# A change to a kernel

A Trainium2 kernel in raw Bass. Each change is traced through the code before it is run; then its result is given, and at the end why.

## The inputs

From the reference program:

~~~python
D_MODEL = 1024
BATCH = 1
SEQ = 256
DEPTH = 1
DEC_BATCH = 8
DEC_SEQ = 1
PAST_LEN = 1024
PAGE_SIZE = 128
GDN_HEADS = 8
GDN_DK = 128
GDN_DV = 128
CONV_WIDTH = 4
GDN_CHUNK = 64
GDN_QK_W = GDN_HEADS * GDN_DK
GDN_V_W = GDN_HEADS * GDN_DV
CONV_DIM = 2 * GDN_QK_W + GDN_V_W
MLA_HEADS = 8
Q_LORA = 512
KV_LORA = 512
QK_NOPE = 128
QK_ROPE = 64
V_HEAD = 128
MLA_V_W = MLA_HEADS * V_HEAD
ROPE_THETA = 10000.0
Q_BLOCK = 128
ATTN_SCALE = (QK_NOPE + QK_ROPE) ** -0.5
N_EXPERTS = 32
TOP_K = 4
D_EXPERT = 1024
SWIGLU_LIMIT = 7.0
SWIGLU_ALPHA = 1.702
EXPERT_BLOCK = 128
NORM_EPS = 1e-6
IN_SIZES = (CONV_DIM, GDN_V_W, GDN_HEADS, GDN_HEADS, Q_LORA, KV_LORA, QK_ROPE, D_MODEL, D_MODEL)
IN_COLS = CONV_DIM + GDN_V_W + 2 * GDN_HEADS + Q_LORA + KV_LORA + QK_ROPE + 2 * D_MODEL
kernel_name = 'hybrid_gdn_mla_moe_adaln_step'
~~~

The reference program's inputs, by name, type and shape:

~~~text
x_prompt: float32 [1, 256, 1024]
x_sample: float32 [8, 1, 1024]
c_prompt: float32 [1, 1024]
c_sample: float32 [8, 1024]
cache_kv: float32 [1, 80, 128, 512]
cache_pe: float32 [1, 80, 128, 64]
state_ssm: float32 [1, 8, 8, 128, 128]
state_conv: float32 [1, 8, 3, 3072]
page_table: int32 [8, 8]
norm_mix_w: float32 [1, 1024]
norm_ffn_w: float32 [1, 1024]
w_ada: float32 [1, 1024, 6144]
b_ada: float32 [1, 6144]
w_in: float32 [1, 1024, 7248]
conv_w: float32 [1, 3072, 4]
A_log: float32 [1, 8]
dt_bias: float32 [1, 8]
gdn_norm_w: float32 [1, 128]
w_o_gdn: float32 [1, 1024, 1024]
q_norm_w: float32 [1, 512]
kv_norm_w: float32 [1, 512]
w_uq: float32 [1, 512, 1536]
w_uk: float32 [1, 8, 512, 128]
w_uv: float32 [1, 8, 512, 128]
w_o_mla: float32 [1, 1024, 1024]
w_out: float32 [1, 1024, 1024]
w_router: float32 [1, 1024, 32]
b_router: float32 [1, 32]
w_gu: float32 [1, 32, 1024, 2048]
b_gu: float32 [1, 32, 2048]
w_dn: float32 [1, 32, 1024, 1024]
b_dn: float32 [1, 32, 1024]
w_ada_final: float32 [1024, 2048]
b_ada_final: float32 [2048]
norm_final_w: float32 [1024]
~~~

## The kernel

This version passes the check below. Parts that the changes do not touch are left out, as marked.

~~~python
from contextlib import ExitStack
import numpy as np
import concourse.bass as bass
from concourse import mybir
F32 = mybir.dt.float32
I32 = mybir.dt.int32
ALU = mybir.AluOpType
ACT = mybir.ActivationFunctionType
AX = mybir.AxisListType.X
P = 128
D = 1024
KD = D // P
NPR = 256
NSA = 8
T = NPR + NSA
H = 8
CONVT = 3 * H
RING = 6
CH = 4096
PAGES = 8
NPHYS = 80
LORA = 4
ROPE = 64
SCALE = (128 + 64) ** -0.5
EPS = 1e-6
NEG = -1e30
NE = 32
SLOT = 64
NJ = 48
NJ1 = NJ + 1
LEVELS = 7
C_ID, C_ONE, C_U, C_STR, C_PERM = 0, 128, 256, 384, 512
C_LEV = 640
C_COS = C_LEV + LEVELS * P
C_SIN = C_COS + T
C_NEG = C_SIN + T
C_IOTA = C_NEG + 384
C_J = C_IOTA + SLOT
C_J64 = C_J + NJ1
C_E = C_J64 + NJ1
C_B8 = C_E + 1
C_EPS = C_B8 + 64
NCONST = C_EPS + 1
S_NMIX, S_NFFN, S_NFIN = 0, 8, 16
S_NQ, S_NKV, S_NGDN = 24, 28, 32
S_BADA = 33
S_ALOG = S_BADA + 64
S_DT = S_ALOG + 8
S_BR = S_DT + 8
S_CW = S_BR + NE
S_WSM = S_CW + CONVT * 4
WSM = 16 + 128 + 32
S_CT = S_WSM + KD * WSM
NSMALL = S_CT + KD * 9
ADA, FIN, QKV, SSM, ZZ, CQ, CKV, UQN, UQR, UK, UV, UKT, KVS = 0, 12, 16, 22, 24, 26, 27, 28, 29, 30, 31, 32, 33
UV2 = KVS + 2 * NSA
OG, GA, OM, GB, WO = UV2 + 1, UV2 + 3, UV2 + 5, UV2 + 7, UV2 + 9
NCH = WO + 2
assert NCH % RING == 0
def build_program(nc, t):
    ctx = ExitStack()
    with ctx:
        def sb(name, shape, dt=F32):
            return ctx.enter_context(nc.sbuf_tensor(name, shape, dt))
        def sem(name):
            return ctx.enter_context(nc.semaphore(name))
        ring = [sb(f"ring{i}", [P, CH]) for i in range(RING)]
        con = sb("con_sb", [P, NCONST])
# ... lines 69 to 72 left out
        regA = sb("regA", [P, CONVT * T])
        regB = sb("regB", [P, H, T])
        samp = regB[:, 0:3, :].rearrange("p a b -> p (a b)")[:, 0:CONVT * 32].rearrange("p (m j b) -> p m j b", m=CONVT, j=4)
        regC = sb("regC", [P, 10240])
        pages_sb = sb("pages_sb", [1, NSA * PAGES], I32)
        bank = [ctx.enter_context(nc.psum_tensor(f"bank{i}", [P, 512], F32)) for i in range(8)]
        ident = con[:, C_ID:C_ID + P]
        ones = con[:, C_ONE:C_ONE + P]
        upto = con[:, C_U:C_U + P]
        before = con[:, C_STR:C_STR + P]
# ... lines 83 to 91 left out
        def cut(reg, at, *shape):
            n = 1
            for s in shape:
                n *= s
            v = reg[:, at:at + n]
            if len(shape) == 2:
                v = v.rearrange("p (a b) -> p a b", b=shape[1])
            if len(shape) == 3:
                v = v.rearrange("p (a b c) -> p a b c", b=shape[1], c=shape[2])
            return v
# ... lines 102 to 111 left out
        AT = cut(regC, 0, 2, G4)
# ... lines 113 to 117 left out
        VB = cut(regC, 6144, 2, G4)
        KBG = cut(regC, 7168, 2, G4)
# ... lines 120 to 149 left out
        yB = cut(regA, 2112, KD, T)
        gsig = cut(regC, mlat, 2, T)
        h2tok = cut(regC, 0, 3, KD, P)
        biases = cut(regC, 8100, NE * 24)
        acc = regB
        yout = cut(regC, 0, KD, T)
        a0 = 0
# ... lines 157 to 170 left out
        rr = cut(regA, 1706, 3, NJ1)
        gg = cut(regA, 1853, 3, NJ1)
        self_ = cut(regA, 2000, 3, SLOT)
        selg = cut(regA, 2192, 3, SLOT)
        selT = cut(regA, 2384, T)
        hg = cut(regA, 2648, KD, SLOT)
        gmn = cut(regA, 3160, 2, 4, SLOT)
        upc = cut(regA, 3672, 2, 4, SLOT)
        sgm = cut(regA, 4184, 2, 4, SLOT)
        actT = cut(regA, 4696, KD, SLOT)
        yTs = cut(regA, 5208, KD, SLOT)
        ytok = cut(regC, 7000, D)
        items = sb("items", [1, 64], I32)
        msq2 = cut(regC, 4000, KD, T)
        mrs2 = cut(regC, 6200, T)
# ... lines 186 to 195 left out
        slot_in = [sem(f"slot_in{i}") for i in range(RING)]
# ... lines 197 to 219 left out
        def stage(name):
            if name not in names:
                names[name] = sem(name)
            return names[name]
# ... lines 224 to 255 left out
        moe_base = list(count)
        def weights(pe, n):
            pe.wait_ge(slot_in[n % RING], arrive[n])
            return ring[n % RING][:, :].rearrange("p (k c) -> p k c", c=512)
        pe_mm = nc.tensor.matmul
        def chunk_k(n, m, k):
            return ring[n % RING][:, k * 512 + m * P:k * 512 + (m + 1) * P]
        moe_read = sem("moe_read")
        gu_half = sem("gu_half")
        sel_new = sem("sel_new")
        selg_new = sem("selg_new")
        gathered = sem("gathered")
        hg_ready = sem("hg_ready")
        selT_turned = sem("selT_turned")
        selT_copied = sem("selT_copied")
        gmin_ready = sem("gmin_ready")
        sig_ready = sem("sig_ready")
        act_ready = sem("act_ready")
        yT_ready = sem("yT_ready")
        y_turned = sem("y_turned")
        ytok_copied = sem("ytok_copied")
        scattered = sem("scattered")
        acc_added = sem("acc_added")
        moe_line = sem("moe_line")
        wgu = t["w_gu"].rearrange("e (p k) n -> e p (k n)", p=P)
        wdn = t["w_dn"].rearrange("e (m p) n -> e p m n", p=P)
        tok_tiles = ((0, P), (1, P), (2, NSA))
        def number_of_items(eng):
            eng.wait_ge(stage("items_ready"), 1)
            return eng.value_load(items[0:1, 0:1], min_val=1, max_val=NJ)
        def moe_loads(sp):
            sp.dma_start(biases[:, :], t["biases"]).then_inc(stage("biases_in"), 16)
            K = number_of_items(sp)
            def load(c, e):
                if c < 4:
                    src = wgu[bass.ds(e, 1), :, CH * c:CH * (c + 1)].rearrange("a p n -> p (a n)")
                    sp.dma_start(ring[c][:, :], src).then_inc(slot_in[c], 16)
                else:
                    src = wdn[bass.ds(e, 1), :, 4 * (c - 4):4 * (c - 3), :].rearrange("a p m n -> p (a m) n")
                    sp.dma_start(ring[c][:, :].rearrange("p (m n) -> p m n", m=4), src).then_inc(slot_in[c], 16)
            e0 = sp.value_load(items[0:1, 1:2], min_val=0, max_val=NE - 1)
            for c in range(RING):
                sp.wait_ge(*used[NCH - RING + c])
                load(c, e0)
            with sp.Fori(1, NJ) as j:
                with sp.If(j < K):
                    e = sp.value_load(items[0:1, bass.ds(j + 1, 1)], min_val=0, max_val=NE - 1)
                    for c in range(RING):
                        sp.wait_ge(moe_read, j * 6 + (c - 5))
                        load(c, e)
        def moe_tensor(pe):
            K = number_of_items(pe)
            def gather(n):
                pe.wait_ge(sel_new, n)
                for k in range(KD):
                    for i, r in tok_tiles:
                        mm = pe_mm(bank[2][:, SLOT * k:SLOT * (k + 1)], lhsT=h2tok[0:r, i, k, :], rhs=self_[0:r, i, :],
                                   start=(i == 0), stop=(i == 2))
                mm.then_inc(gathered, 1)
            pe.wait_ge(stage("rg_copied"), 1)
            gather(1)
            with pe.Fori(0, NJ) as j:
                with pe.If(j < K):
                    pe.wait_ge(hg_ready, j + 1)
                    for c in range(4):
                        pe.wait_ge(slot_in[c], j * 16 + (moe_base[c] + 16))
                        for half in range(2):
                            for kk in range(2):
                                for f in range(8):
                                    m = 4 * half + f % 4 + 8 * (f // 4)
                                    mm = pe_mm(bank[half][:, SLOT * f:SLOT * (f + 1)],
                                               lhsT=ring[c][:, 2048 * kk + P * m:2048 * kk + P * (m + 1)],
                                               rhs=hg[:, 2 * c + kk, :], start=(c == 0 and kk == 0 and f == 0),
                                               stop=(c == 3 and kk == 1 and f == 7), skip_group_check=True)
                            if c == 3 and half == 0:
                                mm.then_inc(gu_half, 1)
                        mm.then_inc(moe_read, 1)
                    gather(j + 2)
                    pe.wait_ge(selg_new, j + 1)
                    pe.wait_ge(acc_added, j * KD + 1)
                    for i, r in tok_tiles:
                        mm = pe_mm(bank[6][0:SLOT, P * i:P * i + r], lhsT=selg[0:r, i, :], rhs=ident[0:r, 0:r], start=True, stop=True)
                    mm.then_inc(selT_turned, 1)
                    for c in range(4, 6):
                        pe.wait_ge(slot_in[c], j * 16 + (moe_base[c] + 16))
                        pe.wait_ge(act_ready, j * 2 + (c - 3))
                        for m in range(4):
                            for d in range(KD):
                                mm = pe_mm(bank[3][:, SLOT * d:SLOT * (d + 1)], lhsT=ring[c][:, D * m + P * d:D * m + P * (d + 1)],
                                           rhs=actT[:, 4 * (c - 4) + m, :], start=(c == 4 and m == 0 and d == 0),
                                           stop=(c == 5 and m == 3 and d == 7), skip_group_check=True)
                        mm.then_inc(moe_read, 1)
                    pe.wait_ge(yT_ready, j + 1)
                    for d in range(KD):
                        mm = pe_mm(bank[4 + d // 4][0:SLOT, P * (d % 4):P * (d % 4 + 1)], lhsT=yTs[:, d, :], rhs=ident, start=True, stop=True)
                    mm.then_inc(y_turned, 1)
                    pe.wait_ge(ytok_copied, j + 1)
                    pe.wait_ge(selT_copied, j + 1)
                    for d in range(KD):
                        if d >= 2:
                            pe.wait_ge(acc_added, j * KD + d)
                        pe_mm(bank[6 + d % 2][:, 0:T], lhsT=ytok[0:SLOT, P * d:P * (d + 1)], rhs=selT[0:SLOT, :],
                              start=True, stop=True).then_inc(scattered, 1)
        def moe_scalar(act):
            A = nc.scalar.activation
            K = number_of_items(act)
            act.wait_ge(gathered, 1)
            A(hg[:, :, :], bank[2][:, :].rearrange("p (k s) -> p k s", k=KD), ACT.Copy).then_inc(hg_ready, 1)
            with act.Fori(0, NJ) as j:
                with act.If(j < K):
                    for x in range(2):
                        act.wait_ge(gmin_ready, j * 2 + (x + 1))
                        A(sgm[:, x, :, :], gmn[:, x, :, :], ACT.Sigmoid, scale=1.702).then_inc(sig_ready, 1)
                    act.wait_ge(gathered, j + 2)
                    A(hg[:, :, :], bank[2][:, :].rearrange("p (k s) -> p k s", k=KD), ACT.Copy).then_inc(hg_ready, 1)
                    act.wait_ge(selT_turned, j + 1)
                    A(selT[0:SLOT, :], bank[6][0:SLOT, 0:T], ACT.Copy).then_inc(selT_copied, 1)
                    act.wait_ge(y_turned, j + 1)
                    A(ytok[0:SLOT, 0:512], bank[4][0:SLOT, :], ACT.Copy)
                    A(ytok[0:SLOT, 512:1024], bank[5][0:SLOT, :], ACT.Copy).then_inc(ytok_copied, 1)
        LINKS = 8
        def moe_vector(dve, link):
            V = nc.vector
            K = number_of_items(dve)
            iota = con[:, C_IOTA:C_IOTA + SLOT]
            dve.wait_ge(stage("biases_in"), 16)
            dve.wait_ge(acc_added, 1)
            def choose(col):
                for i, r in tok_tiles:
                    ins = V.tensor_scalar(self_[0:r, i, :], iota[0:r, :], rr[0:r, i, col], None, ALU.is_equal)
                return ins
            choose(slice(0, 1)).then_inc(sel_new, 1)
            with dve.Fori(0, NJ) as j:
                with dve.If(j < K):
                    e = dve.value_load(items[0:1, bass.ds(j + 1, 1)], min_val=0, max_val=NE - 1)
                    n = [0]
                    def after(ins):
                        n[0] += 1
                        ins.then_inc(moe_line, 1)
                        dve.wait_ge(moe_line, j * LINKS + n[0])
                    def bias(c0, w):
                        return biases[:, bass.ds(e * 24 + c0, w)].unsqueeze(2).to_broadcast([P, w, SLOT])
                    dve.wait_ge(gathered, j + 1)
                    choose(bass.ds(j + 1, 1)).then_inc(sel_new, 1)
                    for i, r in tok_tiles:
                        ins = V.tensor_scalar(selg[0:r, i, :], iota[0:r, :], rr[0:r, i, bass.ds(j, 1)],
                                              gg[0:r, i, bass.ds(j, 1)], ALU.is_equal, ALU.mult)
                    ins.then_inc(selg_new, 1)
                    for x in range(2):
                        if x == 0:
                            dve.wait_ge(gu_half, j + 1)
                        else:
                            dve.wait_ge(moe_read, j * 6 + 4)
                        gu = bank[x][:, :].rearrange("p (f s) -> p f s", f=8)
                        after(V.tensor_tensor(gmn[:, x, :, :], gu[:, 0:4, :], bias(4 * x, 4), ALU.add))
                        V.tensor_scalar(gmn[:, x, :, :], gmn[:, x, :, :], 7.0, None, ALU.min).then_inc(gmin_ready, 1)
                        after(V.tensor_tensor(upc[:, x, :, :], gu[:, 4:8, :], bias(8 + 4 * x, 4), ALU.add))
                        after(V.tensor_scalar(upc[:, x, :, :], upc[:, x, :, :], 7.0, -7.0, ALU.min, ALU.max))
                        after(V.scalar_tensor_tensor(upc[:, x, :, :], upc[:, x, :, :], 1.0, gmn[:, x, :, :], ALU.add, ALU.mult))
                        dve.wait_ge(sig_ready, j * 2 + (x + 1))
                        V.tensor_tensor(actT[:, 4 * x:4 * x + 4, :], upc[:, x, :, :], sgm[:, x, :, :], ALU.mult).then_inc(act_ready, 1)
                    dve.wait_ge(moe_read, j * 6 + 6)
                    V.tensor_tensor(yTs[:, :, :], bank[3][:, :].rearrange("p (d s) -> p d s", d=KD), bias(16, 8), ALU.add).then_inc(yT_ready, 1)
                    for d in range(KD):
                        dve.wait_ge(scattered, j * KD + (d + 1))
                        V.tensor_tensor(acc[:, d, :], acc[:, d, :], bank[6 + d % 2][:, 0:T], ALU.add).then_inc(acc_added, 1)
                    assert n[0] == LINKS
            dve.wait_ge(acc_added, K * KD + 1)
        ssm_view = [ring[(SSM + i) % RING][:, :].rearrange("p (h b v) -> p h b v", h=4, b=NSA) for i in range(2)]
        @block.sync
        def _(sp):
            sp.dma_start(small[:, :], t["small"]).then_inc(inputs_in, 16)
            sp.dma_start(xT[:, :, :], t["xT"]).then_inc(inputs_in, 16)
            sp.dma_start(con[:, :], t["con"]).then_inc(inputs_in, 16)
            sp.dma_start(samp[:, :, :, :], t["convT"]).then_inc(inputs_in, 16)
            sp.dma_start(pages_sb[:, :], t["pages"]).then_inc(stage("pages_in"), 16)
            for n in range(NCH):
                if n >= RING:
                    sp.wait_ge(*used[n - RING])
                dst = ring[n % RING]
                if KVS <= n < UV2:
                    b, what = (n - KVS) // 2, (n - KVS) % 2
                    if n == KVS:
                        sp.wait_ge(stage("pages_in"), 16)
                    src = t["kvT"] if what == 0 else t["kv"]
                    if what == 0:
                        if b >= 2:
                            sp.wait_ge(stage("st_ready"), b - 1)
                        else:
                            sp.wait_ge(stage("oss_ready"), 1)
                            sp.wait_ge(stage("ssmp_stored"), 16)
                    with sp.Fori(0, PAGES) as pg:
                        phys = sp.value_load(pages_sb[0:1, bass.ds(pg + b * PAGES, 1)], min_val=0, max_val=NPHYS - 1)
                        sp.dma_start(dst[:, bass.ds(pg * 512, 512)],
                                     src[bass.ds(phys, 1), :, :].rearrange("a p c -> p (a c)")
                                     ).then_inc(slot_in[n % RING], 16)
                        if what == 0:
                            sp.dma_start(peT[b % 2][0:ROPE, bass.ds(pg * P, P)],
                                         t["peT"][bass.ds(phys, 1), :, :].rearrange("a p c -> p (a c)")
                                         ).then_inc(stage(f"pe_in{b % 2}"), 16)
                elif n == UQR:
                    sp.dma_start(dst[:, 0:2048], t["wpre"][wp_index(n), :, 0:2048]).then_inc(slot_in[n % RING], 16)
                elif SSM <= n < SSM + 2:
                    sp.dma_start(dst[:, :], t["ssm"][n - SSM, :, :]).then_inc(slot_in[n % RING], 16)
                else:
                    sp.dma_start(dst[:, :], t["wpre"][wp_index(n), :, :]).then_inc(slot_in[n % RING], 16)
            moe_loads(sp)
        @block.tensor
        def _(pe):
            def sum_squares(out, sq, k):
                for i in range(k):
                    mm = pe_mm(out, lhsT=ones, rhs=sq(i), start=(i == 0), stop=(i == k - 1))
                return mm
# ... lines 469 to 506 left out
            for c in range(2):
# ... lines 508 to 557 left out
                for g in range(2):
                    pe.wait_ge(stage("x_done"), (c + 1) * 2 * LEVELS if g == 1 else (c + 1) * 2 * LEVELS - 1)
                    for i in range(4):
                        s = slice(i * P, (i + 1) * P)
# ... lines 562 to 592 left out
            for h in range(H):
                if h % 4 == 0:
                    pe.wait_ge(slot_in[(SSM + h // 4) % RING], arrive[SSM + h // 4])
                for b in range(NSA):
                    mm = pe_mm(bank[3][:, h * NSA + b:h * NSA + b + 1], lhsT=ssm_view[h // 4][:, h % 4, b, :],
# ... lines 598 to 653 left out
            for m in range(12):
                n = UQN if m < 8 else UQR
                pe.wait_ge(slot_in[n % RING], arrive[n])
                if m >= 4:
                    pe.wait_ge(stage("q_evac"), m - 3)
                W = 1024 if m < 8 else 512
# ... lines 660 to 669 left out
            pe.wait_ge(stage("lat_normed"), 2)
            pe.wait_ge(slot_in[UK % RING], arrive[UK])
            wk = ring[UK % RING][:, :].rearrange("p (c h n) -> p c h n", c=LORA, h=H)
            for h in range(H):
                pe.wait_ge(stage("kn_evac"), h - 3) if h >= 4 else pe.wait_ge(stage("q_evac"), 12)
                for k in range(LORA):
                    mm = pe_mm(bank[4 + h % 4][:, 0:NPR], lhsT=wk[:, k, h, :], rhs=latT[:, k, 0:NPR], start=(k == 0), stop=(k == LORA - 1))
                mm.then_inc(stage("kn_ready"), 1)
            pe.wait_ge(slot_in[UV % RING], arrive[UV])
            wv = ring[UV % RING][:, :].rearrange("p (c n) -> p c n", c=LORA)
            pe.wait_ge(stage("q_turned"), 4)
# ... lines 681 to 687 left out
            for h in range(H + 1):
                if h < H:
# ... lines 690 to 695 left out
                    pe_mm(s[:, P:384], lhsT=qnT[:, h, P:NPR], rhs=knT[:, h, :], start=True, stop=False)
                    pe_mm(s[:, P:384], lhsT=qpeT[half, h // 2, P:NPR], rhs=kpeT[half, 0:NPR], start=False, stop=True).then_inc(stage("pa_scores"), 1)
                if h >= 1:
                    j = h - 1
# ... lines 700 to 704 left out
                    pe.transpose(w[:, P:256], mp[j % 2][:, P:256], ident)
                    pe.transpose(w[:, 256:384], mp[j % 2][:, 256:384], ident).then_inc(stage("pa_turned"), 1)
                    pe.wait_ge(stage("pa_pcopied"), j + 1)
                    if j >= 2:
# ... lines 709 to 848 left out
        def _(act):
            line = [0]
            def link(ins):
                line[0] += 1
                ins.then_inc(act_line, 1)
                act.wait_ge(act_line, line[0])
            A = nc.scalar.activation
            act.wait_ge(inputs_in, 64)
            A(hT[:, :, :], xT[:, :, :], ACT.Square).then_inc(sq_ready, 1)
            def root(out, sums, scale):
                return A(out, sums, ACT.Sqrt, scale=scale, bias=con[:, C_EPS:C_EPS + 1])
# ... lines 860 to 1054 left out
        def _(dve):
            line = [0]
            V = nc.vector
            def link(ins):
                line[0] += 1
                ins.then_inc(dve_line, 1)
                dve.wait_ge(dve_line, line[0])
            def norm_mod(r, x, out, sc, sh, nw, rs, A9):
                link(V.scalar_tensor_tensor(A9, mod[:, sc:sc + KD, :], 1.0,
                                            small[:, nw:nw + KD].unsqueeze(2).to_broadcast([P, KD, 9]), ALU.add, ALU.mult))
                dve.wait_ge(root_ready, (1, 28, 29)[r])
                link(V.reciprocal(rs, rs))
                link(V.tensor_tensor(out, x, rs.unsqueeze(1).to_broadcast([P, KD, T]), ALU.mult))
                for k in range(KD):
                    link(V.tensor_scalar(out[:, k, 0:NPR], out[:, k, 0:NPR], A9[:, k, 0:1], mod[:, sh + k, 0:1], ALU.mult, ALU.add))
                link(V.tensor_tensor(out[:, :, NPR:T], out[:, :, NPR:T], A9[:, :, 1:9], ALU.mult))
                V.tensor_tensor(out[:, :, NPR:T], out[:, :, NPR:T], mod[:, sh:sh + KD, 1:9], ALU.add).then_inc(h_ready, 1)
                dve.wait_ge(h_ready, r + 1)
# ... lines 1073 to 1141 left out
                    def heads(v):
                        return v.rearrange("p (h t) -> p h t", h=4)
                    def col(v):
                        return v.unsqueeze(2).to_broadcast([P, 4, P])
                    def row(v):
                        return v.unsqueeze(1).to_broadcast([P, 4, P])
# ... lines 1148 to 1199 left out
            V.tensor_tensor(bgm[0:NSA, 1, :].rearrange("p (h b) -> p h b", h=H), eye8,
                            g_tok[0:NSA, 2, :].unsqueeze(2).to_broadcast([NSA, H, NSA]), ALU.mult).then_inc(stage("bgm_ready"), 1)
            dve.wait_ge(stage("sample_products"), 3)
            dve.wait_ge(stage("kts_copied"), 1)
# ... lines 1204 to 1208 left out
            def spread(h):
                if h >= 2:
                    dve.wait_ge(stage("outer"), h - 1)
                V.tensor_tensor(vnm[0:NSA, h % 2, :].rearrange("p (b v) -> p b v", b=NSA),
                                bank[h // 4][0:NSA, (h % 4) * P:(h % 4 + 1) * P].unsqueeze(1).to_broadcast([NSA, NSA, P]),
                                ident[0:NSA, 0:NSA].unsqueeze(2).to_broadcast([NSA, NSA, P]), ALU.mult).then_inc(stage("vnm_ready"), 1)
            spread(0)
            for h in range(H):
                if h + 1 < H:
                    spread(h + 1)
                S = ssm_view[h // 4][:, h % 4, :, :]
# ... lines 1220 to 1233 left out
            def rotate(x, turned):
                link(V.tensor_tensor(rot[:, :], turned, sinT, ALU.mult))
                link(V.tensor_tensor(x, x, cosT, ALU.mult))
                return V.tensor_tensor(x, x, rot[:, :], ALU.add)
            dve.wait_ge(stage("kpe_turned"), 1)
            rotate(kpeT[:, :], bank[1][:, 0:T]).then_inc(stage("kpe_rot"), 1)
            for w in range(2):
                dve.wait_ge(root_ready, 26 + w)
                link(V.reciprocal(mrs[:, w, :], mrs[:, w, :]))
                for i in range(LORA):
# ... lines 1244 to 1248 left out
                    else:
                        ins.then_inc(stage("lat_normed"), 1)
            dve.wait_ge(stage("kpe_rot"), 1)
            for i in range(4):
# ... lines 1253 to 1255 left out
            def normalise(j):
                dve.wait_ge(stage("pa_exp"), j + 1)
                st = mstat[:, j % 2, :]
                link(V.reciprocal(st[:, 6:8], st[:, 4:6]))
                link(V.tensor_scalar(mp[j % 2][:, 0:P], mp[j % 2][:, 0:P], st[:, 6:7], None, ALU.mult))
                V.tensor_scalar(mp[j % 2][:, P:384], mp[j % 2][:, P:384], st[:, 7:8], None, ALU.mult).then_inc(stage("pa_probs"), 1)
            for h in range(H + 1):
                if h < H:
# ... lines 1264 to 1268 left out
                    link(V.tensor_reduce(st[:, 1:2], msc[h % 2][:, P:384], AX, ALU.max))
                    V.tensor_scalar(st[:, 2:4], st[:, 0:2], -SCALE, None, ALU.mult).then_inc(stage("pa_max"), 1)
                if h >= 1:
                    normalise(h - 1)
            for b in range(NSA):
# ... lines 1274 to 1278 left out
                S = ps_[b % 2]
# ... lines 1280 to 1284 left out
                link(V.tensor_reduce(st[:, 0:1], S[0:NSA, :], AX, ALU.max))
                V.tensor_scalar(st[:, 1:2], st[:, 0:1], -SCALE, None, ALU.mult).then_inc(stage("s_max"), 1)
                dve.wait_ge(stage("s_exp"), b + 1)
                link(V.reciprocal(st[:, 3:4], st[:, 2:3]))
                V.tensor_scalar(S[0:NSA, :], S[0:NSA, :], st[:, 3:4], None, ALU.mult).then_inc(stage("p_ready"), 1)
            dve.wait_ge(stage("out_evac"), 8)
            for i in range(16):
# ... lines 1292 to 1317 left out
            for i in range(3):
                link(V.max(v8[:, i, :], lg[:, i, :]))
            V.tensor_scalar(rst[:, 0, :], v8[:, :, 0], -1.0, None, ALU.mult).then_inc(stage("v8_ready"), 1)
            fourth = v8[:, :, 3:4].to_broadcast([P, 3, NE])
            link(V.tensor_tensor(sel[:, :, :], lg[:, :, :], fourth, ALU.is_gt))
# ... lines 1323 to 1336 left out
            link(V.reciprocal(rst[:, 3, :], rst[:, 2, :]))
            V.tensor_tensor(gate[:, :, :], ex[:, :, :], rst[:, 3, :].unsqueeze(2).to_broadcast([P, 3, NE]), ALU.mult).then_inc(stage("sel_ready"), 1)
            dve.wait_ge(stage("route"), 1)
            link(V.tensor_copy(cntc[0:NE, 4:5], bank[7][0:NE, 0:1]))
            link(V.tensor_scalar(cntc[0:NE, 0:1], cntc[0:NE, 4:5], 0.0, None, ALU.is_gt))
            for i in range(1, 5):
# ... lines 1343 to 1345 left out
                else:
                    ins.then_inc(stage("blocks"), 1)
            dve.wait_ge(stage("blocks"), 1)
            dve.wait_ge(stage("route"), 2)
# ... lines 1350 to 1359 left out
            link(V.tensor_copy(items[0:1, 1:1 + NJ1], bank[7][0:1, 8:8 + NJ1]))
            V.tensor_copy(items[0:1, 0:1], bank[7][0:1, 2:3]).then_inc(stage("items_ready"), 1)
            dve.wait_ge(stage("route"), 4)
            for i, n in ((0, P), (1, P), (2, NSA)):
# ... lines 1364 to 1367 left out
                else:
                    ins.then_inc(stage("rg_copied"), 1)
            dve.wait_ge(stage("rg_copied"), 1)
            dve.wait_ge(stage("items_ready"), 1)
# ... lines 1372 to 1374 left out
            link(V.tensor_tensor(acc[:, :, NPR:T], acc[:, :, NPR:T], mod[:, 40:48, 1:9], ALU.mult))
            V.tensor_tensor(xT[:, :, NPR:T], xT[:, :, NPR:T], acc[:, :, NPR:T], ALU.add).then_inc(stage("x2_ready"), 1)
            norm_mod(2, xT[:, :, :], yout[:, :, :], 56, 48, S_NFIN, mrs2[:, :], modA2[:, :, :])
        @block.gpsimd
        def _(pool):
            pool.wait_ge(h_ready, 1)
            pool.wait_ge(silu_done, CONVT + 1)
            pool.wait_ge(proj_evac, CONVT)
            pool.dma_start(t["o_convp"], convp[:, :, :]).then_inc(stored, 16)
            pool.dma_start(t["o_convs"], samp[:, :, :, :]).then_inc(stored, 16)
            pool.wait_ge(stage("gd_out"), 4)
            pool.dma_start(t["o_ssmp"], Sst[:, :, :]).then_inc(stage("ssmp_stored"), 16)
            for i in range(2):
                pool.wait_ge(stage("snew"), 4 * i + 4)
                pool.wait_ge(stage("oss_ready"), 1)
                pool.dma_start(t["o_ssms"][i, :, :], ring[(SSM + i) % RING][:, :]).then_inc(stage(f"ssm_stored{i}"), 16)
            pool.wait_ge(stage("kpe_rot"), 1)
            pool.dma_start(t["o_kpe"], kpeT[0:ROPE, :]).then_inc(stored, 16)
            pool.wait_ge(stage("lat_normed"), 2)
            pool.dma_start(t["o_lat"], latT[:, :, :]).then_inc(stored, 16)
            pool.wait_ge(stage("out_ready"), 8)
            nc.gpsimd.memset(acc[:, :, :], 0.0).then_inc(acc_added, 1)
            pool.wait_ge(h_ready, 3)
            pool.dma_start(t["o_y"], yout[:, :, :]).then_inc(stored, 16)
            pool.wait_ge(stored, 80)
            pool.wait_ge(stage("ssm_stored0"), 16)
            pool.wait_ge(stage("ssm_stored1"), 16)
            pool.wait_ge(stage("ssmp_stored"), 16)
Q0, Z0, B0, CQ0, CKV0, KPE0, GA0, GB0 = 0, 3072, 4096, 4112, 4624, 5136, 5200, 6224
def wp_index(n):
    if n < SSM:
        return n
    if n < KVS:
        return n - 2
    return n - 2 - 2 * NSA
def lay_out(i):
    f = np.float32
    def cols(w, c0, n):
        w = w[:, c0:c0 + 512 * n].reshape(-1, P, n, 512)
        return w.transpose(2, 1, 0, 3).reshape(n, P, -1)
    def vec(v):
        return v.reshape(-1, P).T
    w_in = i["w_in"][0]
    w_uq = i["w_uq"][0].reshape(LORA, P, H, 192)
    half = np.zeros((P, 2048), f)
# ... lines 1420 to 1432 left out
    con = np.zeros((P, NCONST), f)
# ... lines 1434 to 1452 left out
    con[:, C_J64:C_J64 + NJ1] = SLOT * np.arange(NJ1) + 1
    con[:, C_E] = n
    con[:, C_EPS] = EPS
    con[:, C_B8:C_B8 + 64] = np.where(np.eye(8) > 0, 0, NEG).reshape(64)
    small = np.empty((P, NSMALL), f)
    small[:, S_NMIX:S_NMIX + 8] = vec(i["norm_mix_w"])
    small[:, S_NFFN:S_NFFN + 8] = vec(i["norm_ffn_w"])
# ... lines 1460 to 1476 left out
    kv = i["cache_kv"][0]
    return {
        "small": small,
        "biases": np.concatenate([i["b_gu"][0].reshape(NE, 16, P), i["b_dn"][0].reshape(NE, 8, P)],
                                 1).transpose(2, 0, 1).reshape(P, -1),
        "con": con,
        "xT": x.T.reshape(KD, P, T).transpose(1, 0, 2),
        "convT": conv,
# ... lines 1485 to 1493 left out
OUTS = {
# ... lines 1495 to 1497 left out
def kernel(**inputs):
# ... lines 1499 to 1502 left out
    t = {k: nc.dram_tensor(k, v.shape, mybir.dt.from_np(v.dtype), kind="ExternalInput").ap() for k, v in arrays.items()}
    for k, shape in OUTS.items():
        t[k] = nc.dram_tensor(k, shape, F32, kind="ExternalOutput").ap()
    build_program(nc, t)
    r = run_bass_kernel_spmd(nc, [arrays], core_ids=[0]).results[0]
    def rows(v):
        return v.transpose(2, 1, 0).reshape(v.shape[2], -1)
# ... lines 1510 to 1518 left out
~~~

## The check

Each version is built for the chip and then run in the instruction-level simulator with its race detector on. The run must end, and the outputs must be finite and agree with the reference within bounds. A version can fail by a data race, a semaphore race, a deadlock, NaN or inf, wrong values, a read of memory that it has not written, or a refusal by the build. The simulator fills memory that was never written with NaN and refuses most reads of bytes that still belong to an earlier tile. The race detector takes semaphore waits and drains, with what follows from them, as order. Queue order serves between TensorE's matmuls and transposes, except in the row-tile case below; on another engine it does not order a compute instruction's write after an earlier compute instruction's read, whatever the distance. It also counts as data races, when nothing orders them, two engines on one PSUM bank and 32-partition quadrant, reads included; two matmuls from different row tiles of one tiling mode into one bank and quadrant; and two Pool instructions in which different Q7 cores both read or both write the same 16 partitions, the cores being counted from each operand's start partition. A wait on an engine's compute instruction covers its earlier compute instructions. Most reads of SBUF or PSUM bytes last written under another tensor's name are refused, padding included.

## Change 1, to the kernel above

~~~diff
--- before.py
+++ after.py
@@ -40,7 +40,8 @@
 C_E = C_J64 + NJ1
 C_B8 = C_E + 1
 C_EPS = C_B8 + 64
-NCONST = C_EPS + 1
+C_TWO = C_EPS + 1
+NCONST = C_TWO + P
 S_NMIX, S_NFFN, S_NFIN = 0, 8, 16
 S_NQ, S_NKV, S_NGDN = 24, 28, 32
 S_BADA = 33
@@ -75,7 +76,8 @@
         samp = regB[:, 0:3, :].rearrange("p a b -> p (a b)")[:, 0:CONVT * 32].rearrange("p (m j b) -> p m j b", m=CONVT, j=4)
         regC = sb("regC", [P, 10240])
         pages_sb = sb("pages_sb", [1, NSA * PAGES], I32)
-        bank = [ctx.enter_context(nc.psum_tensor(f"bank{i}", [P, 512], F32)) for i in range(8)]
+        banks = ctx.enter_context(nc.psum_tensor("banks", [P, 8, 512], F32))
+        bank = [banks[:, i, :] for i in range(8)]
         ident = con[:, C_ID:C_ID + P]
         ones = con[:, C_ONE:C_ONE + P]
         upto = con[:, C_U:C_U + P]
@@ -150,7 +152,6 @@
         yB = cut(regA, 2112, KD, T)
         gsig = cut(regC, mlat, 2, T)
         h2tok = cut(regC, 0, 3, KD, P)
-        biases = cut(regC, 8100, NE * 24)
         acc = regB
         yout = cut(regC, 0, KD, T)
         a0 = 0
@@ -171,15 +172,17 @@
         rr = cut(regA, 1706, 3, NJ1)
         gg = cut(regA, 1853, 3, NJ1)
         self_ = cut(regA, 2000, 3, SLOT)
-        selg = cut(regA, 2192, 3, SLOT)
-        selT = cut(regA, 2384, T)
-        hg = cut(regA, 2648, KD, SLOT)
-        gmn = cut(regA, 3160, 2, 4, SLOT)
-        upc = cut(regA, 3672, 2, 4, SLOT)
-        sgm = cut(regA, 4184, 2, 4, SLOT)
-        actT = cut(regA, 4696, KD, SLOT)
-        yTs = cut(regA, 5208, KD, SLOT)
-        ytok = cut(regC, 7000, D)
+        selg = cut(regA, 2192, 3, 2, SLOT)
+        selT = cut(regA, 2576, T)
+        gtok = cut(regA, 2840, 512)
+        hg = cut(regA, 3352, 4, P)
+        gmn = cut(regA, 3864, 512)
+        upc = cut(regA, 4376, 512)
+        sgm = cut(regA, 4888, 512)
+        act_ = cut(regA, 5400, 512)
+        actT = cut(regC, 7000, 4, P)
+        ytok = cut(regC, 7512, 512)
+        brow = cut(regC, 8100, 3 * 512)
         items = sb("items", [1, 64], I32)
         msq2 = cut(regC, 4000, KD, T)
         mrs2 = cut(regC, 6200, T)
@@ -261,30 +264,34 @@
         def chunk_k(n, m, k):
             return ring[n % RING][:, k * 512 + m * P:k * 512 + (m + 1) * P]
         moe_read = sem("moe_read")
-        gu_half = sem("gu_half")
+        gu_ready = sem("gu_ready")
         sel_new = sem("sel_new")
         selg_new = sem("selg_new")
         gathered = sem("gathered")
+        gtok_copied = sem("gtok_copied")
+        g_turned = sem("g_turned")
         hg_ready = sem("hg_ready")
         selT_turned = sem("selT_turned")
         selT_copied = sem("selT_copied")
         gmin_ready = sem("gmin_ready")
         sig_ready = sem("sig_ready")
         act_ready = sem("act_ready")
-        yT_ready = sem("yT_ready")
-        y_turned = sem("y_turned")
+        a_turned = sem("a_turned")
+        actT_ready = sem("actT_ready")
         ytok_copied = sem("ytok_copied")
         scattered = sem("scattered")
         acc_added = sem("acc_added")
         moe_line = sem("moe_line")
+        brow_in = sem("brow_in")
         wgu = t["w_gu"].rearrange("e (p k) n -> e p (k n)", p=P)
         wdn = t["w_dn"].rearrange("e (m p) n -> e p m n", p=P)
         tok_tiles = ((0, P), (1, P), (2, NSA))
+        HALF = D // 2
+        both = con[0:2, C_TWO:C_TWO + P]
         def number_of_items(eng):
             eng.wait_ge(stage("items_ready"), 1)
             return eng.value_load(items[0:1, 0:1], min_val=1, max_val=NJ)
         def moe_loads(sp):
-            sp.dma_start(biases[:, :], t["biases"]).then_inc(stage("biases_in"), 16)
             K = number_of_items(sp)
             def load(c, e):
                 if c < 4:
@@ -293,134 +300,163 @@
                 else:
                     src = wdn[bass.ds(e, 1), :, 4 * (c - 4):4 * (c - 3), :].rearrange("a p m n -> p (a m) n")
                     sp.dma_start(ring[c][:, :].rearrange("p (m n) -> p m n", m=4), src).then_inc(slot_in[c], 16)
+            def load_bias(e):
+                sp.dma_start(brow[0:2, :], t["biases"][bass.ds(e, 1), :, :].rearrange("a h n -> h (a n)")).then_inc(brow_in, 16)
             e0 = sp.value_load(items[0:1, 1:2], min_val=0, max_val=NE - 1)
             for c in range(RING):
                 sp.wait_ge(*used[NCH - RING + c])
                 load(c, e0)
+            load_bias(e0)
             with sp.Fori(1, NJ) as j:
                 with sp.If(j < K):
                     e = sp.value_load(items[0:1, bass.ds(j + 1, 1)], min_val=0, max_val=NE - 1)
                     for c in range(RING):
                         sp.wait_ge(moe_read, j * 6 + (c - 5))
                         load(c, e)
+                    load_bias(e)
         def moe_tensor(pe):
             K = number_of_items(pe)
             def gather(n):
                 pe.wait_ge(sel_new, n)
-                for k in range(KD):
-                    for i, r in tok_tiles:
-                        mm = pe_mm(bank[2][:, SLOT * k:SLOT * (k + 1)], lhsT=h2tok[0:r, i, k, :], rhs=self_[0:r, i, :],
-                                   start=(i == 0), stop=(i == 2))
+                for i, r in tok_tiles:
+                    for y in range(2):
+                        mm = pe_mm(bank[2][SLOT * y:SLOT * (y + 1), :], lhsT=self_[0:r, i, :],
+                                   rhs=h2tok[0:r, i, 4 * y:4 * y + 4, :].rearrange("p k c -> p (k c)"),
+                                   start=(i == 0), stop=(i == 2), skip_group_check=True)
                 mm.then_inc(gathered, 1)
+            def turn_gathered(n):
+                pe.wait_ge(gtok_copied, n)
+                for q in range(4):
+                    mm = pe_mm(bank[3][:, P * q:P * (q + 1)], lhsT=gtok[:, P * q:P * (q + 1)], rhs=ident, start=True, stop=True)
+                mm.then_inc(g_turned, 1)
+            def scatter(j):
+                pe.wait_ge(ytok_copied, j + 1)
+                pe.wait_ge(selT_copied, j + 1)
+                for q in range(4):
+                    b = (6, 2)[q % 2]
+                    if q >= 2:
+                        pe.wait_ge(acc_added, j * 4 + q)
+                    for y in range(2):
+                        r = slice(SLOT * y, SLOT * (y + 1))
+                        mm = pe_mm(bank[b + y][:, 0:T], lhsT=ytok[r, P * q:P * (q + 1)], rhs=selT[r, :], start=True, stop=True)
+                    mm.then_inc(scattered, 1)
             pe.wait_ge(stage("rg_copied"), 1)
             gather(1)
+            turn_gathered(1)
             with pe.Fori(0, NJ) as j:
                 with pe.If(j < K):
                     pe.wait_ge(hg_ready, j + 1)
                     for c in range(4):
                         pe.wait_ge(slot_in[c], j * 16 + (moe_base[c] + 16))
-                        for half in range(2):
-                            for kk in range(2):
-                                for f in range(8):
-                                    m = 4 * half + f % 4 + 8 * (f // 4)
-                                    mm = pe_mm(bank[half][:, SLOT * f:SLOT * (f + 1)],
-                                               lhsT=ring[c][:, 2048 * kk + P * m:2048 * kk + P * (m + 1)],
-                                               rhs=hg[:, 2 * c + kk, :], start=(c == 0 and kk == 0 and f == 0),
-                                               stop=(c == 3 and kk == 1 and f == 7), skip_group_check=True)
-                            if c == 3 and half == 0:
-                                mm.then_inc(gu_half, 1)
+                        for kk in range(2):
+                            k = 2 * c + kk
+                            for x in range(4):
+                                mm = pe_mm(bank[x // 2][SLOT * (x % 2):SLOT * (x % 2 + 1), :],
+                                           lhsT=hg[:, k % 4, SLOT * (k // 4):SLOT * (k // 4 + 1)],
+                                           rhs=ring[c][:, 2048 * kk + HALF * x:2048 * kk + HALF * (x + 1)],
+                                           start=(k == 0), stop=False, skip_group_check=True)
                         mm.then_inc(moe_read, 1)
+                        if c == 0:
+                            scatter(j)
+                            pe.wait_ge(selg_new, j + 1)
+                            for i, r in tok_tiles:
+                                mm = pe_mm(bank[4][:, P * i:P * i + r], lhsT=selg[0:r, i, :, :].rearrange("p a s -> p (a s)"),
+                                           rhs=ident[0:r, 0:r], start=True, stop=True)
+                            mm.then_inc(selT_turned, 1)
+                    pe.wait_ge(brow_in, j * 16 + 16)
+                    for x in range(2):
+                        mm = pe_mm(bank[x][:, :], lhsT=both, rhs=brow[0:2, HALF * x:HALF * (x + 1)], start=False, stop=True, skip_group_check=True)
+                    mm.then_inc(gu_ready, 1)
+                    pe.wait_ge(acc_added, j * 4 + 5)
                     gather(j + 2)
-                    pe.wait_ge(selg_new, j + 1)
-                    pe.wait_ge(acc_added, j * KD + 1)
-                    for i, r in tok_tiles:
-                        mm = pe_mm(bank[6][0:SLOT, P * i:P * i + r], lhsT=selg[0:r, i, :], rhs=ident[0:r, 0:r], start=True, stop=True)
-                    mm.then_inc(selT_turned, 1)
-                    for c in range(4, 6):
-                        pe.wait_ge(slot_in[c], j * 16 + (moe_base[c] + 16))
-                        pe.wait_ge(act_ready, j * 2 + (c - 3))
-                        for m in range(4):
-                            for d in range(KD):
-                                mm = pe_mm(bank[3][:, SLOT * d:SLOT * (d + 1)], lhsT=ring[c][:, D * m + P * d:D * m + P * (d + 1)],
-                                           rhs=actT[:, 4 * (c - 4) + m, :], start=(c == 4 and m == 0 and d == 0),
-                                           stop=(c == 5 and m == 3 and d == 7), skip_group_check=True)
-                        mm.then_inc(moe_read, 1)
-                    pe.wait_ge(yT_ready, j + 1)
-                    for d in range(KD):
-                        mm = pe_mm(bank[4 + d // 4][0:SLOT, P * (d % 4):P * (d % 4 + 1)], lhsT=yTs[:, d, :], rhs=ident, start=True, stop=True)
-                    mm.then_inc(y_turned, 1)
-                    pe.wait_ge(ytok_copied, j + 1)
-                    pe.wait_ge(selT_copied, j + 1)
-                    for d in range(KD):
-                        if d >= 2:
-                            pe.wait_ge(acc_added, j * KD + d)
-                        pe_mm(bank[6 + d % 2][:, 0:T], lhsT=ytok[0:SLOT, P * d:P * (d + 1)], rhs=selT[0:SLOT, :],
-                              start=True, stop=True).then_inc(scattered, 1)
+                    turn_gathered(j + 2)
+                    pe.wait_ge(selT_copied, j + 2)
+                    pe.wait_ge(act_ready, j + 1)
+                    for q in range(4):
+                        mm = pe_mm(bank[4][:, P * q:P * (q + 1)], lhsT=act_[:, P * q:P * (q + 1)], rhs=ident, start=True, stop=True)
+                        if q % 2 == 1:
+                            mm.then_inc(a_turned, 1)
+                    for m in range(8):
+                        c = 4 + m // 4
+                        if m % 4 == 0:
+                            pe.wait_ge(slot_in[c], j * 16 + (moe_base[c] + 16))
+                        if m == 0:
+                            pe.wait_ge(actT_ready, j * 2 + 1)
+                        if m == 2:
+                            pe.wait_ge(actT_ready, j * 2 + 2)
+                        for y in range(2):
+                            mm = pe_mm(bank[5][SLOT * y:SLOT * (y + 1), :], lhsT=actT[:, m % 4, SLOT * (m // 4):SLOT * (m // 4 + 1)],
+                                       rhs=ring[c][:, D * (m % 4) + HALF * y:D * (m % 4) + HALF * (y + 1)],
+                                       start=(m == 0), stop=False, skip_group_check=True)
+                        if m == 3:
+                            mm.then_inc(moe_read, 1)
+                    pe_mm(bank[5][:, :], lhsT=both, rhs=brow[0:2, 2 * HALF:3 * HALF], start=False, stop=True, skip_group_check=True).then_inc(moe_read, 1)
+            scatter(K)
         def moe_scalar(act):
             A = nc.scalar.activation
             K = number_of_items(act)
             act.wait_ge(gathered, 1)
-            A(hg[:, :, :], bank[2][:, :].rearrange("p (k s) -> p k s", k=KD), ACT.Copy).then_inc(hg_ready, 1)
+            A(gtok[:, :], bank[2][:, :], ACT.Copy).then_inc(gtok_copied, 1)
+            act.wait_ge(g_turned, 1)
+            A(hg[:, :, :], bank[3][:, :].rearrange("p (q s) -> p q s", q=4), ACT.Copy).then_inc(hg_ready, 1)
             with act.Fori(0, NJ) as j:
                 with act.If(j < K):
-                    for x in range(2):
-                        act.wait_ge(gmin_ready, j * 2 + (x + 1))
-                        A(sgm[:, x, :, :], gmn[:, x, :, :], ACT.Sigmoid, scale=1.702).then_inc(sig_ready, 1)
+                    act.wait_ge(selT_turned, j + 1)
+                    A(selT[:, :], bank[4][:, 0:T], ACT.Copy).then_inc(selT_copied, 1)
+                    act.wait_ge(gmin_ready, j + 1)
+                    A(sgm[:, :], gmn[:, :], ACT.Sigmoid, scale=1.702).then_inc(sig_ready, 1)
                     act.wait_ge(gathered, j + 2)
-                    A(hg[:, :, :], bank[2][:, :].rearrange("p (k s) -> p k s", k=KD), ACT.Copy).then_inc(hg_ready, 1)
-                    act.wait_ge(selT_turned, j + 1)
-                    A(selT[0:SLOT, :], bank[6][0:SLOT, 0:T], ACT.Copy).then_inc(selT_copied, 1)
-                    act.wait_ge(y_turned, j + 1)
-                    A(ytok[0:SLOT, 0:512], bank[4][0:SLOT, :], ACT.Copy)
-                    A(ytok[0:SLOT, 512:1024], bank[5][0:SLOT, :], ACT.Copy).then_inc(ytok_copied, 1)
-        LINKS = 8
+                    A(gtok[:, :], bank[2][:, :], ACT.Copy).then_inc(gtok_copied, 1)
+                    act.wait_ge(g_turned, j + 2)
+                    A(hg[:, :, :], bank[3][:, :].rearrange("p (q s) -> p q s", q=4), ACT.Copy).then_inc(hg_ready, 1)
+                    for y in range(2):
+                        act.wait_ge(a_turned, j * 2 + (y + 1))
+                        A(actT[:, 2 * y:2 * y + 2, :], bank[4][:, 256 * y:256 * (y + 1)].rearrange("p (q s) -> p q s", q=2),
+                          ACT.Copy).then_inc(actT_ready, 1)
+                    act.wait_ge(moe_read, j * 6 + 6)
+                    A(ytok[:, :], bank[5][:, :], ACT.Copy).then_inc(ytok_copied, 1)
+        LINKS = 2
         def moe_vector(dve, link):
             V = nc.vector
             K = number_of_items(dve)
             iota = con[:, C_IOTA:C_IOTA + SLOT]
-            dve.wait_ge(stage("biases_in"), 16)
             dve.wait_ge(acc_added, 1)
+            V.memset(selT[:, :], 0.0).then_inc(selT_copied, 1)
+            V.memset(ytok[:, :], 0.0).then_inc(ytok_copied, 1)
             def choose(col):
                 for i, r in tok_tiles:
                     ins = V.tensor_scalar(self_[0:r, i, :], iota[0:r, :], rr[0:r, i, col], None, ALU.is_equal)
                 return ins
+            def add(j):
+                for q in range(4):
+                    b = (6, 2)[q % 2]
+                    dve.wait_ge(scattered, j * 4 + (q + 1))
+                    pair = acc[:, q::4, :]
+                    V.tensor_tensor(pair, pair, banks[:, b:b + 2, 0:T], ALU.add).then_inc(acc_added, 1)
             choose(slice(0, 1)).then_inc(sel_new, 1)
             with dve.Fori(0, NJ) as j:
                 with dve.If(j < K):
-                    e = dve.value_load(items[0:1, bass.ds(j + 1, 1)], min_val=0, max_val=NE - 1)
                     n = [0]
                     def after(ins):
                         n[0] += 1
                         ins.then_inc(moe_line, 1)
                         dve.wait_ge(moe_line, j * LINKS + n[0])
-                    def bias(c0, w):
-                        return biases[:, bass.ds(e * 24 + c0, w)].unsqueeze(2).to_broadcast([P, w, SLOT])
                     dve.wait_ge(gathered, j + 1)
                     choose(bass.ds(j + 1, 1)).then_inc(sel_new, 1)
                     for i, r in tok_tiles:
-                        ins = V.tensor_scalar(selg[0:r, i, :], iota[0:r, :], rr[0:r, i, bass.ds(j, 1)],
-                                              gg[0:r, i, bass.ds(j, 1)], ALU.is_equal, ALU.mult)
+                        ins = V.tensor_scalar(selg[0:r, i, :, :], iota[0:r, :].unsqueeze(1).to_broadcast([r, 2, SLOT]),
+                                              rr[0:r, i, bass.ds(j, 1)], gg[0:r, i, bass.ds(j, 1)], ALU.is_equal, ALU.mult)
                     ins.then_inc(selg_new, 1)
-                    for x in range(2):
-                        if x == 0:
-                            dve.wait_ge(gu_half, j + 1)
-                        else:
-                            dve.wait_ge(moe_read, j * 6 + 4)
-                        gu = bank[x][:, :].rearrange("p (f s) -> p f s", f=8)
-                        after(V.tensor_tensor(gmn[:, x, :, :], gu[:, 0:4, :], bias(4 * x, 4), ALU.add))
-                        V.tensor_scalar(gmn[:, x, :, :], gmn[:, x, :, :], 7.0, None, ALU.min).then_inc(gmin_ready, 1)
-                        after(V.tensor_tensor(upc[:, x, :, :], gu[:, 4:8, :], bias(8 + 4 * x, 4), ALU.add))
-                        after(V.tensor_scalar(upc[:, x, :, :], upc[:, x, :, :], 7.0, -7.0, ALU.min, ALU.max))
-                        after(V.scalar_tensor_tensor(upc[:, x, :, :], upc[:, x, :, :], 1.0, gmn[:, x, :, :], ALU.add, ALU.mult))
-                        dve.wait_ge(sig_ready, j * 2 + (x + 1))
-                        V.tensor_tensor(actT[:, 4 * x:4 * x + 4, :], upc[:, x, :, :], sgm[:, x, :, :], ALU.mult).then_inc(act_ready, 1)
-                    dve.wait_ge(moe_read, j * 6 + 6)
-                    V.tensor_tensor(yTs[:, :, :], bank[3][:, :].rearrange("p (d s) -> p d s", d=KD), bias(16, 8), ALU.add).then_inc(yT_ready, 1)
-                    for d in range(KD):
-                        dve.wait_ge(scattered, j * KD + (d + 1))
-                        V.tensor_tensor(acc[:, d, :], acc[:, d, :], bank[6 + d % 2][:, 0:T], ALU.add).then_inc(acc_added, 1)
+                    add(j)
+                    dve.wait_ge(gu_ready, j + 1)
+                    V.tensor_scalar(gmn[:, :], bank[0][:, :], 7.0, None, ALU.min).then_inc(gmin_ready, 1)
+                    after(V.tensor_scalar(upc[:, :], bank[1][:, :], 7.0, -7.0, ALU.min, ALU.max))
+                    after(V.scalar_tensor_tensor(upc[:, :], upc[:, :], 1.0, gmn[:, :], ALU.add, ALU.mult))
+                    dve.wait_ge(sig_ready, j + 1)
+                    V.tensor_tensor(act_[:, :], upc[:, :], sgm[:, :], ALU.mult).then_inc(act_ready, 1)
                     assert n[0] == LINKS
-            dve.wait_ge(acc_added, K * KD + 1)
+            add(K)
+            dve.wait_ge(acc_added, K * 4 + 5)
         ssm_view = [ring[(SSM + i) % RING][:, :].rearrange("p (h b v) -> p h b v", h=4, b=NSA) for i in range(2)]
         @block.sync
         def _(sp):
@@ -1453,6 +1489,7 @@
     con[:, C_J64:C_J64 + NJ1] = SLOT * np.arange(NJ1) + 1
     con[:, C_E] = n
     con[:, C_EPS] = EPS
+    con[0:2, C_TWO:C_TWO + P] = np.arange(2)[:, None] == n[None] // 64
     con[:, C_B8:C_B8 + 64] = np.where(np.eye(8) > 0, 0, NEG).reshape(64)
     small = np.empty((P, NSMALL), f)
     small[:, S_NMIX:S_NMIX + 8] = vec(i["norm_mix_w"])
@@ -1477,8 +1514,8 @@
     kv = i["cache_kv"][0]
     return {
         "small": small,
-        "biases": np.concatenate([i["b_gu"][0].reshape(NE, 16, P), i["b_dn"][0].reshape(NE, 8, P)],
-                                 1).transpose(2, 0, 1).reshape(P, -1),
+        "biases": np.concatenate([i["b_gu"][0].reshape(NE, 2, 2, 512), i["b_dn"][0].reshape(NE, 1, 2, 512)],
+                                 1).transpose(0, 2, 1, 3).reshape(NE, 2, -1),
         "con": con,
         "xT": x.T.reshape(KD, P, T).transpose(1, 0, 2),
         "convT": conv,
~~~

### Trace

**Step 1. The diff, hunk by hunk.**
- `C_TWO`, `NCONST`: `con` grows by 128 columns (512 bytes per partition).
- PSUM: eight tensors become one, `banks` [P, 8, 512]; `bank[i]` is now a view.
- `biases` goes. In regA: `selg` 2192..2576, `selT` ..2840, `gtok` ..3352, `hg` ..3864, `gmn` ..4376, `upc` ..4888, `sgm` ..5400, `act_` ..5912. In regC: `actT` 7000..7512, `ytok` ..8024, `brow` 8100..9636.
- Semaphores: `gu_ready`, `gtok_copied`, `g_turned`, `a_turned`, `actT_ready`, `brow_in` come; `gu_half`, `yT_ready`, `y_turned` and `stage("biases_in")` go.
- `moe_loads`: a bias row pair per item.
- `moe_tensor`: tokens are stationary and weights move; banks 0/1 hold gate/up, 2/3 gather and turn, 4 `selT` and `act_` turns, 5 down, 6/7 and 2/3 scatter, now one trip late.
- `moe_scalar`, `moe_vector`: matching copies, two zero memsets, `LINKS = 2`, adds over bank pairs.
- `lay_out`: `C_TWO` rows, biases as [NE, 2, 1536].

**Step 2. Are the new constants and biases right?** `np.arange(2)[:, None] == n[None] // 64` makes row h one on columns 64h..64h+63. `transpose(0, 2, 1, 3)` puts gate, up and down half h in row h. So `lhsT=both, rhs=brow[0:2, HALF * x:...]` adds half h's bias to partitions 64h.., matching `bank[x // 2][SLOT * (x % 2):...]`. `lay_out` is partly left out, but these lines agree with the layout.

**Step 3. Spaces.** regA ends at 5912 of 6336; regC at 9636 of 10240. Some SBUF declarations are unseen, so the total cannot be formed; growth is 512 bytes.

**Step 4. Does the brow DMA overwrite live bytes?** `load_bias(e)` for trip j follows the wait `moe_read >= j*6 + 0`, the bias matmul of the down product in trip j-1. That covers both uses of `brow`. PE waits `brow_in, j * 16 + 16`; only one such DMA is in flight. For j=0: 16; j=1: 32. Counts hold.

**Step 5. Gather and turn.** Is the feature order kept? Gather output row 64y+s holds k = 4y..4y+3. The turn of column block q gives [c, 64y+s] for k=4y+q, and the product reads `hg[:, k % 4, SLOT * (k // 4):...]`. These agree. Accumulation bits: `start=(i == 0)` is issued for each y, and y=0 covers quadrants 0-1, y=1 quadrants 2-3. The Trainium skill's PSUM page says that clearing is per bank and written quadrants, so the halves do not disturb one another. Gate/up and down start both halves too, and the bias then accumulates.

**Step 6. Scatter and `acc_added`.** The pool's memset gives 1. In trip 0, `scatter(0)` needs `ytok_copied >= 1` and `selT_copied >= 1`, met by the two DVE memsets. Could an ACT increment meet them instead? ACT's first `selT_copied` needs `selT_turned` 1, which PE issues after `scatter(0)`; its first `ytok_copied` needs `moe_read` 6. So no. q=2 waits for 4j+2, the add of q=0; q=3 for 4j+3. Before `gather(j + 2)` the wait is 4j+5, all four adds. At j=1: 6, 7, 9. After the loop `scatter(K)` reaches 4K+5, as the last wait says. Row tile 0 writes banks 6 and 2, row tile 64 banks 7 and 3, so the two tiles do not share a bank within the scatter. `acc[:, q::4, :]` names q and q+4, matching banks b and b+1.

**Step 7. Is bank 2/3 free when `scatter(j)` writes it?** PE has waited `hg_ready, j + 1`, an ACT copy later than `gtok`'s copy of bank 2 and itself the reader of bank 3. Both reads are covered.

**Step 8. The `selT` turn in bank 4.** The previous trip's last readers of bank 4 are the two `actT` copies; PE waited `actT_ready` 2j before getting here. ACT's `selT` copy follows `selT_turned`; PE waits `selT_copied, j + 2` before the next writes into bank 4. That use is closed on both sides.

**Step 9. The `act_` turn in bank 4.** PE runs:

`mm = pe_mm(bank[4][:, P * q:P * (q + 1)], lhsT=act_[:, P * q:P * (q + 1)], rhs=ident, ...)`
`if q % 2 == 1: mm.then_inc(a_turned, 1)`

ACT runs `act.wait_ge(a_turned, j * 2 + (y + 1))` and then reads `bank[4][:, 256 * y:256 * (y + 1)]`. At j=0: q=0 and q=1 write columns 0..255, and q=1 raises `a_turned` to 1. With value 1, ACT's y=0 copy may start: it reads bank 4, all 128 partitions, columns 0..255. Does PE wait before q=2? No wait stands inside the q loop, so q=2 and q=3 follow at once and write columns 256..511 of the same bank, on all four quadrants. Does ACT wait for them? Only for y=1, where the target is 2. Could an earlier ACT wait imply q=3? Before the copy, ACT waited on `g_turned, j + 2`, which precedes the q loop. So PE's writes of q=2,3 and ACT's y=0 read are unordered.

Do disjoint columns excuse it? The PSUM page of the Trainium skill says that a TensorE write and a ScalarE read on one bank and quadrant collide, disjoint columns included, and the check counts two engines on one bank and quadrant as a race. This place fails. The removed code signalled `gu_half` with its two halves in `bank[half]`, different banks; here both halves lie in bank 4.

**Step 10. Down product.** m=0 waits `actT_ready` 2j+1, m=2 waits 2j+2. m=0..3 use ring 4, m=4..7 ring 5 with `actT[:, m % 4, 64 * (m // 4)]`, feature 128m+p; correct. `moe_read` per trip: 4, then m=3, then the bias matmul: 6. ACT's `ytok` copy waits 6j+6, and the next trip's `scatter` waits for that copy before PE writes bank 5 again.

**Step 11. DVE chain.** `gmn` is read by `scalar_tensor_tensor` after the `upc` link's wait, which covers the earlier `gmn` write. `LINKS = 2` matches two `after` calls. Rewrites of `upc` and `act_` in trip j+1 follow `gu_ready` j+2, which PE issues after waiting `act_ready` j+1 and reading `act_`. `selg` in trip j follows `gathered` j+1, issued after its reader in trip j-1. All ordered.

**Step 12. Deadlock.** Trip j: PE's `scatter(j)` needs earlier copies; the adds release 4j+5; `choose` releases `sel_new` j+2; ACT needs `gmin_ready`, which needs `gu_ready`, issued before the gather. No cycle.

**Step 13. Weighing.** Values, counts and regions hold on the printed lines. The bank 4 overlap occurs in the first trip and on every later one, with no ordering edge on any schedule, so the race detector should report TensorE writing bank 4 against ScalarE reading it. Builder refusal from the view-based banks or the stepped slice is less likely. The forecast is a data race.

Verdict before the run: it fails with a data race (chance of passing: 4 in 100).

### Result

The version failed with a data race.

~~~text
PsumBankConflict: PSUM bank conflict (core 0): Activation READ(banks) and the earlier PE WRITE(banks) both use PSUM bank 4, partitions 0-31, and nothing orders them: the earlier instruction is PE instruction #3070 and engine Activation is only synchronized with PE instructions through #3068.
Prior Instruction I-4567 :  PE Matmult out=[dt.float32@banks_set+2432:[[4096, 128], [1, 128]]] in=[dt.float32@con_sb_set:[[2804, 128], [1, 128]], dt.float32@regA_set+5784:[[6336, 128], [1, 128]]] start_tensor_calc=True stop_tensor_calc=True tile_size=(128, 128) tile_position=(0, 0)  update:S[a_turned]++1
Current Instruction I-5478 : ACT Activation wait:S[a_turned]>=R[Activation_tmp_5475] out=[dt.float32@regC_set+7000:[[10240, 128], [1, 256]]] in=[dt.float32@banks_set+2048:[[4096, 128], [1, 256]], 0, 1, 0] func=ActivationFunctionType.Copy  update:S[actT_ready]++1
~~~

## Trying a fix

Step 9 found this. PE #3070 writes `banks` at 2432 = 4·512 + 128·3, so `q=3`; Activation, reading from 2048, is ordered only through #3068, `q=1`. The second half needs a free bank: bank 0, already released by `act_ready`, keeps both signals.

~~~diff
--- before.py
+++ after.py
@@ -374,5 +374,5 @@
                     pe.wait_ge(act_ready, j + 1)
                     for q in range(4):
-                        mm = pe_mm(bank[4][:, P * q:P * (q + 1)], lhsT=act_[:, P * q:P * (q + 1)], rhs=ident, start=True, stop=True)
+                        mm = pe_mm(bank[(4, 0)[q // 2]][:, P * q:P * (q + 1)], lhsT=act_[:, P * q:P * (q + 1)], rhs=ident, start=True, stop=True)
                         if q % 2 == 1:
                             mm.then_inc(a_turned, 1)
@@ -412,5 +412,5 @@
                     for y in range(2):
                         act.wait_ge(a_turned, j * 2 + (y + 1))
-                        A(actT[:, 2 * y:2 * y + 2, :], bank[4][:, 256 * y:256 * (y + 1)].rearrange("p (q s) -> p q s", q=2),
+                        A(actT[:, 2 * y:2 * y + 2, :], bank[(4, 0)[y]][:, 256 * y:256 * (y + 1)].rearrange("p (q s) -> p q s", q=2),
                           ACT.Copy).then_inc(actT_ready, 1)
                     act.wait_ge(moe_read, j * 6 + 6)
~~~

While ACT copies bank 4, PE writes bank 0. DVE's reads of bank 0 end before `act_ready`, and PE waits for `actT_ready` 2j+2 before the next trip's gate product, so both sides of the new use are closed. No count or space total moves. The remaining risk is a second fault in the later copies, the down product or `scatter(K)`, hidden by this stop; the recounted waits there hold, so a pass is likely. Chance of passing: 87 in 100.

The patched version passed the check.

The pass confirms that splitting the turn of `act_` over banks 4 and 0 removes the conflict in the simulator; the patched version was not run on a chip. It cures the fault. No wait is added and no line of the change is taken back: `a_turned` still rises after each half, so the y=0 copy may still overlap the writes of q=2 and q=3.

## Why change 1 failed

The check's own rule decides: two engines on one bank and 32-partition quadrant need an order between them, reads included, whichever columns they use. Before the change nothing turned `act_`: DVE wrote `actT` directly, and the half-way signal `gu_half` stood between two different banks.

A chip would be exposed too. The PSUM page of the Trainium skill measured a TensorE write against a ScalarE read as raising `PSUM_COLLISION`, with colliding readers mostly getting wrong data. This kernel on a chip: not run.

The trace in hindsight. Step 9 decided it, and it holds: it ruled out cover from `g_turned` and refused disjoint columns as an excuse. Recounted: the `acc_added` waits at j=1 are 6, 7 and 9; `moe_read` rises by 6 per trip; regA ends at 5912 of 6336, regC at 9636 of 10240. Step 2 leaned on the partly left-out `lay_out`, and step 3 on unseen SBUF declarations. The patched version keeps the view-based `banks`, the `acc[:, q::4, :]` slice and the `brow` layout, and its pass settles the doubts about a builder refusal and, in the simulator, about the values.

To carry over. When a change signals a consumer on another engine half-way through filling one PSUM bank, check that the remaining writes go to a different bank or quadrant, that they wait for that read, or that the read waits for the last of them; disjoint columns do not separate the two.
